# A change to a kernel

A Trainium2 kernel in raw Bass. Each change is traced through the code before it is run; then its result is given, and at the end why.

## The inputs

From the reference program:

~~~python
D_MODEL = 2048
BATCH = 1
SEQ = 256
DEPTH = 2
EPS = 1e-6
N_EVEN = (DEPTH + 1) // 2
N_ODD = DEPTH // 2
D_A = D_MODEL // 2
POOL_WINDOWS = (2, 4, 8, 16)
N_POOL_GROUPS = len(POOL_WINDOWS)
G_A = D_A // N_POOL_GROUPS
D_B = D_MODEL // 2
H_B = 4
DH_B = D_B // H_B
CHUNK = 128
D_IN_AB = D_A + 2 * D_B
D_MIX_AB = D_A + D_B
D_C = D_MODEL
CONV_K = 31
D_FF = ((8 * D_MODEL // 3 + 255) // 256) * 256
kernel_name = "hybrid_pool_sgu_conformer_block"
_drawn_inputs = setup_inputs
def setup_inputs(seed: int = 0) -> dict:
    key = jax.random.key(seed)
    ks = jax.random.split(key, 32)
    f32 = jnp.float32
    nrm = lambda k, shape, scale: (jax.random.normal(k, shape, f32) * scale).astype(f32)
    gain = lambda k, shape: 1.0 + 0.05 * jax.random.normal(k, shape, f32)
    bias = lambda k, shape: 0.02 * jax.random.normal(k, shape, f32)
    NE, NO, L = N_EVEN, N_ODD, DEPTH
    return {
        "x": jax.random.normal(ks[0], (BATCH, SEQ, D_MODEL), f32),
        "ab_norm_pre": gain(ks[1], (NE, D_MODEL)),
        "ab_w_in": nrm(ks[2], (NE, D_MODEL, D_IN_AB), D_MODEL ** -0.5),
        "a_w_group": nrm(ks[3], (NE, N_POOL_GROUPS, G_A, G_A), G_A ** -0.5),
        "a_scale": 0.5 + 0.1 * jax.random.normal(ks[4], (NE, D_A), f32),
        "b_ln_g": gain(ks[5], (NE, D_B)),
        "b_ln_b": bias(ks[6], (NE, D_B)),
        "b_w_s": nrm(ks[7], (NE, H_B, CHUNK, CHUNK), CHUNK ** -0.5),
        "b_b_s": gain(ks[8], (NE, H_B, CHUNK)),
        "ab_w_out": nrm(ks[9], (NE, D_MIX_AB, D_MODEL), D_MIX_AB ** -0.5),
        "ab_norm_post": gain(ks[10], (NE, D_MODEL)),
        "c_norm_pre": gain(ks[11], (NO, D_MODEL)),
        "c_w_pw1": nrm(ks[12], (NO, D_MODEL, 2 * D_C), D_MODEL ** -0.5),
        "c_b_pw1": bias(ks[13], (NO, 2 * D_C)),
        "c_w_dw": nrm(ks[14], (NO, CONV_K, D_C), CONV_K ** -0.5),
        "c_b_dw": bias(ks[15], (NO, D_C)),
        "c_ln_g": gain(ks[16], (NO, D_C)),
        "c_ln_b": bias(ks[17], (NO, D_C)),
        "c_w_pw2": nrm(ks[18], (NO, D_C, D_MODEL), D_C ** -0.5),
        "c_b_pw2": bias(ks[19], (NO, D_MODEL)),
        "c_norm_post": gain(ks[20], (NO, D_MODEL)),
        "f_norm_pre": gain(ks[21], (L, D_MODEL)),
        "f_w_gate": nrm(ks[22], (L, D_MODEL, D_FF), D_MODEL ** -0.5),
        "f_w_up": nrm(ks[23], (L, D_MODEL, D_FF), D_MODEL ** -0.5),
        "f_w_down": nrm(ks[24], (L, D_FF, D_MODEL), D_FF ** -0.5),
        "f_norm_post": gain(ks[25], (L, D_MODEL)),
    }
def setup_inputs(seed=0):
    import zlib
    import numpy as np
    out = dict(_drawn_inputs(seed))
    spreads = {}
    factors = {'b_ln_b': 5.994, 'c_b_pw1': 4.765, 'c_ln_b': 5.033, 'c_b_pw2': 3.196}
    for name, (base, spread) in spreads.items():
        noise = np.random.default_rng([zlib.crc32(name.encode()), seed]).standard_normal(out[name].shape)
        drawn = base * np.exp(spread * noise) if base else spread * noise
        out[name] = __import__('jax').numpy.asarray(drawn.astype(out[name].dtype))
    for name, factor in factors.items():
        out[name] = (out[name] * factor).astype(out[name].dtype)
    return out
~~~

## The kernel

This version passes the check below. Parts that the changes do not touch are left out, as marked.

~~~python
from contextlib import ExitStack
import concourse.bass as bass
import numpy as np
from concourse import mybir
F32 = mybir.dt.float32
F32R = mybir.dt.float32r
ALU = mybir.AluOpType
ACT = mybir.ActivationFunctionType
AX = mybir.AxisListType
P = 128
D = 2048
SEQ = 256
T = SEQ // P
KT = D // P
# ... lines 15 to 25 left out
BANK = 512
FFC = DFF // BANK
# ... lines 28 to 38 left out
RESCALED = ((4, 4), (0, 2), (2, 2))
# ... lines 40 to 45 left out
SUM_BATCHES = ((2, 4), (4, 6), (6, 8), (0, 2))
# ... lines 47 to 52 left out
Q_OUT = 12
Q_F0 = Q_OUT + 8
Q_FF = FFC * KT // 4
Q_DOWN = 2 * FT // 4
Q_PW1 = Q_F0 + Q_FF + Q_DOWN
Q_PW2 = Q_PW1 + CCH
Q_F1 = Q_PW2 + 8
Q_END = Q_F1 + Q_FF + Q_DOWN
Y_LAST = [(Q_OUT + 3, Q_OUT + 7), (Q_F0 + Q_FF + FFC - 1, Q_PW1 - 1), (Q_PW2 + 3, Q_F1 - 1), (Q_F1 + Q_FF + FFC - 1, Q_END - 1)]
# ... lines 62 to 66 left out
Q_POOL0, Q_POOL1 = Q_PW1, Q_PW2 + 1
ASIDE = [q0 + 4 * i for q0 in (Q_F0, Q_F1) for i in range(2, FFC)]
# ... lines 69 to 76 left out
def used_count(q, s):
    return q * 4 + (s + 1)
def aside_by(q, s):
    return sum((at, 3) <= (q, s) for at in ASIDE)
def is_aside(q, s):
    return s == 3 and q in ASIDE
def lo_count(q, s, after_pool=False, asides=0):
    if isinstance(q, int):
        asides = aside_by(q, s)
    return (q - (Q_POOL1 - Q_POOL0 if after_pool else 0)) * 4 + (s + 1 - HALVED - asides)
def y_square(e, t, c):
    at = 2 * t + c if c < 2 else 2 + c + t * (4 if e == 1 else 2)
    return 8 + 16 * e + at
def x_square(b, t, c):
    if b == 0:
        return 4 * t + c
    if b == 2 and t == 0:
        return 8 + 16 * (b - 1) + (6 if c < 2 else 8) + c
    return 8 + 16 * (b - 1) + 8 + 4 * t + c
def by_tile_halves(t, c):
    return 4 * (c // 2) + 2 * t + c % 2
def added(b, t, c):
    if b == 4 and t == 1:
        return 8 * (b - 1) + 4 + c
    return 8 * (b - 1) + (4 * t + c if b % 2 == 0 else by_tile_halves(t, c)) + 1
def turned(b, t, c):
    return 8 * (b - 1) + (4 * t + c if b == 2 else by_tile_halves(t, c)) + 1
def parted(b, t, c):
    return 8 * ((b - 1) // 2) + by_tile_halves(t, c) + 1
def gate_sum(layer, i, c):
    return LAYER_SUMS * layer + sum(len(fast_quads(n)) for n in range(1, i)) + fast_quads(i).index(c) + 1
def down_sum(layer, j, c):
    return LAYER_SUMS * layer + GATE_SUMS + (len(FAST_DOWN[0]) if j else 0) + c - FAST_DOWN[j][0] + 1
def closing(layer, n):
    return CLOSED * layer + n
# ... lines 112 to 118 stand in the diff
    with ExitStack() as ctx:
        sb = lambda name, shape, dt=F32: ctx.enter_context(nc.sbuf_tensor(name, shape, dt))
        row = lambda name, shape, dt=F32: ctx.enter_context(nc.sbuf_tensor(name, shape, dt, align_bytes=ROW))
        sem = lambda name: ctx.enter_context(nc.semaphore(name))
        vecs = sb("vecs", [P, V_ALL])
        ident = sb("ident", [P, P])
        ones = sb("ones", [P, P])
        warm = sb("warm", [P, 1])
        pow_exp = sb("pow_exp", [P, 1])
        y_sums = sb("y_sums", [P, T, 5])
        x_sums = sb("x_sums", [P, T, 5])
        y_var = sb("y_var", [P, T, 2])
        x_var = sb("x_var", [P, T, 2])
        y_rs = sb("y_rs", [P, T])
        x_rs = sb("x_rs", [P, T])
        x = row("x", [P, T, D])
        xT_hi = row("xT_hi", [P, KT, SEQ], F32R)
        xT_lo = row("xT_lo", [P, KT, SEQ], F32R)
        raw = row("raw", [P, 4, UNIT])
        w_hi = row("w_hi", [P, 4, UNIT], F32R)
        w_lo = row("w_lo", [P, 4, UNIT], F32R)
        gpost = row("gpost", [P, D])
        tok = row("tok", [P, D])
        junk = row("junk", [P, 2, BANK], mybir.dt.bfloat16)
        rs_diag = tok[:, 0:T * P].rearrange("p (t n) -> p t n", n=P)
        acc = ctx.enter_context(nc.psum_tensor("acc", [P, 8, BANK], F32))
        with ExitStack() as m:
            mrow = lambda name, shape, dt=F32: m.enter_context(nc.sbuf_tensor(name, shape, dt, align_bytes=ROW))
            xT_raw = mrow("xT_raw", [P, KT, SEQ])
            c_raw = mrow("c_raw", [P, 4, UNIT])
        with ExitStack() as m:
            mb = lambda name, shape, dt=F32: m.enter_context(nc.sbuf_tensor(name, shape, dt))
            mrow = lambda name, shape, dt=F32: m.enter_context(nc.sbuf_tensor(name, shape, dt, align_bytes=ROW))
            mix_hi = mrow("mix_hi", [P, KT, SEQ], F32R)
            mix_lo = mrow("mix_lo", [P, KT, SEQ], F32R)
# ... lines 154 to 164 left out
        with ExitStack() as m:
            mb = lambda name, shape, dt=F32: m.enter_context(nc.sbuf_tensor(name, shape, dt))
            mrow = lambda name, shape, dt=F32: m.enter_context(nc.sbuf_tensor(name, shape, dt, align_bytes=ROW))
            cT_hi = mrow("cT_hi", [P, KT, SEQ], F32R)
            cT_lo = mrow("cT_lo", [P, KT, SEQ], F32R)
            conv = mrow("conv", [P, KT, SEQ])
# ... lines 171 to 180 left out
            taps = mb("taps", [P, KT, TAPS])
# ... lines 182 to 186 left out
        with ExitStack() as m:
            mb = lambda name, shape, dt=F32: m.enter_context(nc.sbuf_tensor(name, shape, dt))
            mrow = lambda name, shape, dt=F32: m.enter_context(nc.sbuf_tensor(name, shape, dt, align_bytes=ROW))
# ... lines 190 to 194 left out
        with ExitStack() as m:
            mrow = lambda name, shape, dt=F32: m.enter_context(nc.sbuf_tensor(name, shape, dt, align_bytes=ROW))
# ... lines 197 to 200 left out
        with ExitStack() as m:
            mrow = lambda name, shape, dt=F32: m.enter_context(nc.sbuf_tensor(name, shape, dt, align_bytes=ROW))
            mrow("under_hidden", [P, 2 * FT, SEQ])
            down_raw_sum = mrow("down_raw_sum", [P, 3 * BANK])
            down_sum_lo = mrow("down_sum_lo", [P, 3 * BANK], F32R)
        with ExitStack() as m:
            mrow = lambda name, shape, dt=F32: m.enter_context(nc.sbuf_tensor(name, shape, dt, align_bytes=ROW))
# ... lines 208 to 211 left out
        hs_hi = xT_hi[:].rearrange("p (a b) n -> p a (b n)", b=2)
# ... lines 213 to 236 left out
        lo_ready = sem("lo_ready")
        lo_ready_pool = sem("lo_ready_pool")
        lo_ready_aside = sem("lo_ready_aside")
        units_used = sem("units_used")
# ... lines 241 to 288 left out
        hid_stored = sem("hid_stored")
        hid_fetched = sem("hid_fetched")
# ... lines 291 to 342 left out
        def wait_sum(eng, t, ready0, count0, q):
            if t == 0:
                eng.wait_ge(ready0, count0)
            else:
                eng.wait_ge(units_used, used_count(q, 3))
# ... lines 348 to 374 left out
        def _(sp):
            def load(q, s):
                sp.dma_start(raw[:, s, :], d_units[q * 4 + s]).then_inc(raw_landed[s], 16)
            def load_xT(n):
                k0, k1 = X_PARTS[n]
                sp.dma_start(xT_raw[:, k0:k1, :], d_xT[:, k0:k1, :]).then_inc(xT_landed[n], 16)
            def load_half(s, h):
                hs = slice(h * BANK, (h + 1) * BANK)
                sp.dma_start(raw[:, s, hs], d_units[s, :, hs]).then_inc(first_landed[2 * s + h], 16)
            load_xT(0)
            sp.dma_start(vecs[:], d_vecs).then_inc(vecs_landed, 16)
            for s in range(HALVED):
                load_half(s, 0)
                load_half(s, 1)
                load_xT(s + 1)
            for s in range(HALVED, 4):
                load(0, s)
            load_xT(3)
            for q in range(1, Q_A + 1):
                for s in range(4):
                    if q == 1 and s < HALVED:
                        sp.wait_ge(first_lo_ready, 2 * s + 2)
                    else:
                        sp.wait_ge(lo_ready, lo_count(q - 1, s))
                    load(q, s)
                if q < 3:
                    load_xT(q + 3)
                if q == 2:
                    sp.dma_start(ident[:], d_ident).then_inc(ident_landed, 16)
            def load_quads(first, end, ready, count):
                with sp.Fori(first, end) as q:
                    for s in range(4):
                        sp.wait_ge(ready, count(q - 1, s))
                        load(q, s)
            def load_quad(q, after_pool, ss=range(4)):
                for s in ss:
                    if is_aside(q - 1, s):
                        sp.wait_ge(lo_ready_aside, aside_by(q - 1, s))
                    else:
                        sp.wait_ge(lo_ready, lo_count(q - 1, s, after_pool))
                    load(q, s)
            def store_hidden(i, layer):
                for t in range(T):
                    sp.wait_ge(hid_turned[t], i + (FFC * layer + 1))
                src = tok[:, DA:].rearrange("p (t n) -> p t n", t=T)
                sp.dma_start(d_hid.rearrange("t p n -> p t n"), src).then_inc(hid_stored, 16)
            def fetch_hidden(i, layer):
                sp.wait_ge(hid_stored, i * 16 + (FFC * layer + 1) * 16)
                if i == FFC - 1:
                    sp.wait_ge(hT_lo_ready, 22 * layer + 20)
                src = d_hid.rearrange("t (i a) (q n) -> q a (t i) n", a=32, n=P)
                for quadrant in range(4):
                    dst = tok[32 * quadrant:32 * (quadrant + 1), 0:DA].rearrange("p (i n) -> p i n", n=P)
                    sp.dma_start(dst, src[quadrant]).then_inc(hid_fetched, 16)
            def load_ffn(layer, q0):
                pool = layer == 1
                for i in range(1, FFC):
                    load_quad(i * 4 + q0, pool, (0, 1))
                    if i > 1:
                        fetch_hidden(i - 2, layer)
                    load_quad(i * 4 + q0, pool, (2, 3))
                    for c in range(1, 4):
# ... lines 437 to 453 stand in the diff
                sp.dma_start(tok[row:row + 1, :], d_bpw2[0:1, :]).then_inc(bpw2_landed, 16)
# ... lines 455 to 461 stand in the diff
                    if t == 1 and c == 0:
                        sp.wait_ge(last_added, 1)
                    else:
                        sp.wait_ge(x_ready, added(4, t, c))
                    sp.dma_start(d_out[t * P:(t + 1) * P, cs], x[:, t, cs]).then_inc(out_stored, 16)
            sp.wait_ge(out_stored, 16 * 4 * T)
        @block.gpsimd
        def _(pool):
            def inv_root(ready, count, out, var, done):
                pool.wait_ge(ready, count)
                nc.gpsimd.tensor_tensor(out, var, pow_exp[:].to_broadcast([P, out.shape[-1]]), ALU.pow).then_inc(done, 1)
            def load_post(e):
                if e:
                    pool.wait_ge(y_gained, 8 * e)
                if e % 2:
                    pool.wait_ge(sum_lo_ready, LAYER_SUMS * (e // 2) + GATE_SUMS)
                pool.dma_start(gpost[:], d_post[e:e + 1, :].to_broadcast([P, D])).then_inc(post_landed, 16)
            def norm_in(b):
                for t in range(T):
                    inv_root(x_var_ready, 2 * b + t + 1, x_rs[:, t:t + 1], x_var[:, t, 1:2], x_rs_ready)
            def split(q, s):
                pool.wait_ge(hi_ready, hi_count(q, s))
                nc.gpsimd.tensor_tensor(w_lo[:, s, :], raw[:, s, :], w_hi[:, s, :],
                                        ALU.subtract).then_inc(lo_ready_pool, 1)
            def split_aside(q0):
                for i in range(2, FFC):
                    q = q0 + 4 * i
                    pool.wait_ge(hi_ready, hi_count(q, 3))
                    nc.gpsimd.tensor_tensor(w_lo[:, 3, :], raw[:, 3, :], w_hi[:, 3, :], ALU.subtract).then_inc(lo_ready_aside, 1)
            def norm_out(e):
                y = [(y_var_ready, 2 * e + t + 1, y_rs[:, t:t + 1], y_var[:, t, 1:2], y_rs_ready) for t in range(T)]
                x_ = [(x_var_ready, 2 * e + t + 3, x_rs[:, t:t + 1], x_var[:, t, 1:2], x_rs_ready) for t in range(T)]
                if e == 1:
# ... lines 495 to 497 left out
                    pool.wait_ge(lo_ready_pool, lo_pool_count(Q_PW1, 0))
                    for s in range(1, 4):
                        split(Q_PW1, s)
# ... lines 501 to 533 left out
            split_aside(Q_F0)
# ... lines 535 to 547 left out
            for c in range(1, CCH):
                for s in range(4):
                    split(Q_PW1 + c, s)
# ... lines 551 to 562 left out
            split_aside(Q_F1)
# ... lines 564 to 566 left out
        def _(act):
# ... lines 568 to 576 left out
            def split(q, s, gain=None):
                act.wait_ge(raw_landed[s], landings(q, s) * 16)
                if not (isinstance(q, int) and q == 0):
                    act.wait_ge(units_used, used_count(q - 1, s))
                scale = 1.0 if gain is None else vecs[:, gain:gain + 1]
                nc.scalar.activation(w_hi[:, s, :], raw[:, s, :], ACT.Copy, scale=scale).then_inc(hi_ready, 1)
# ... lines 583 to 626 left out
            def scale_hi(layer, n, gain):
                act.wait_ge(x_joined, len(RESCALED) * layer + n + 1)
                k0, ks = RESCALED[n]
                for k in range(ks):
# ... lines 631 to 730 left out
            open_ffn(0, 0, Q_F0, V_PRE["f0"])
            def ffn(layer, q0, gain, par, e):
# ... lines 733 to 743 left out
                def hi_hid(i, t):
                    act.wait_ge(hid_fetched, i * 64 + (FFC * layer + 1) * 64)
# ... lines 746 to 750 left out
                    act.wait_ge(raw_sum_ready, n)
                    if n > 1:
                        act.wait_ge(sums_used, n - 1)
                    nc.scalar.activation(sum_hi[:], raw_sum, ACT.Copy).then_inc(sum_hi_ready, 1)
                    if rescale:
                        scale_hi(layer, 2, gain)
                    for s in (2, 3):
                        split(q, s)
                def keep_first(filled, z, dst):
                    act.wait_ge(shared_filled, filled)
                    nc.scalar.activation(dst[:, 0, :], acc[:, shared_bank(z, 0), :], ACT.Copy).then_inc(first_kept, 1)
                def hi_rows(n, dst, src):
                    act.wait_ge(rows_ready, n)
                    nc.scalar.activation(dst, src, ACT.Copy).then_inc(rows_hi_ready, 1)
                rows = (1 + len(SUM_BATCHES)) * layer
                for i in range(1, FFC):
                    q = i * 4 + q0
                    for s in range(4):
                        split(q, s, gain + s if i == 1 else None)
                        if i > 1 and s == 2:
                            hi_hid(i - 2, 0)
                            hi_hid(i - 2, 1)
                    silu(i - 1, 0)
                    silu(i - 1, 1)
                    if i == 1:
                        hi_rows(rows + 1, xs_hi[:], gate_raw_sum.rearrange("p (a c) -> p a c", c=BANK))
                    for c in range(1, 4):
                        if c in fast_quads(i):
                            split_fast(q + c, gate_sum(layer, i, c), gate_raw_sum, i == 1 and c == 2)
                        else:
                            for s in range(4):
                                split(q + c, s)
                                if i == 1 and c == 1 and s == 2:
                                    scale_hi(layer, 1, gain)
# ... lines 785 to 790 stand in the diff
                        q = qd + j * FFC + c
                        if c in FAST_DOWN[j]:
                            split_fast(q, down_sum(layer, j, c), down_raw_sum[:])
                        elif c == FFC - 1:
                            split(q, 0)
                            split(q, 1)
                            keep_first(2 * closing(layer, CLOSED - 2 + j) + 2, z, last_parts if j else first_parts)
                            split(q, 2)
                            split(q, 3)
# ... lines 800 to 805 stand in the diff
                                    hi_hid(FFC - 2, 0)
                                    hi_hid(FFC - 2, 1)
# ... lines 808 to 819 stand in the diff
                            square_y(e, par, 0, (0, 1))
                            square_y(e, par, 1, (0, 1))
            ffn(0, Q_F0, V_PRE["f0"], 1, 1)
            c_gain = V_PRE["c"]
            def spread_rs(b, t):
                act.wait_ge(x_rs_ready, 2 * b + t + 1)
                nc.scalar.activation(rs_diag[:, t, :], ident[:], ACT.Copy, scale=x_rs[:, t:t + 1]).then_inc(rs_diag_ready, 1)
            def hi_xc(t, ks):
                for k in ks:
                    act.wait_ge(x_turned, turned(2, t, k // 4))
                    nc.scalar.activation(xT_hi[:, k, t * P:(t + 1) * P], pairs(turn_bank(2, 1, t, k // 4))[:, k % 4, :], ACT.Copy,
                                         scale=vecs[:, c_gain + k:c_gain + k + 1]).then_inc(xc_hi_ready, 1)
            square_y(1, 1, 0, (2, 3))
            split(Q_PW1, 0)
            square_x(2, 0, (0, 1))
            square_y(1, 1, 1, (2, 3))
            square_x(2, 0, (2, 3))
# ... lines 837 to 850 stand in the diff
                for row in (0, 32):
                    nc.scalar.activation(bias_rows[row:row + 1, :], tok[row:row + 1, :], ACT.Copy).then_inc(bias_hi_ready, 1)
                act.wait_ge(consts_set, 2)
                nc.scalar.activation(ones_r[:], ones[0:64, :], ACT.Copy).then_inc(bias_hi_ready, 1)
            def gate(n):
                act.wait_ge(units_used, used_count(Q_PW1 + n, 3))
                if n >= RING:
                    act.wait_ge(glu_ready, n - RING + 1)
                nc.scalar.activation(sig[:, n % RING, :], acc[:, n % RING, SEQ:2 * SEQ], ACT.Sigmoid,
                                     bias=vecs[:, V_BG + n:V_BG + n + 1]).then_inc(sig_ready, 1)
            def begin_taps(n):
                act.wait_ge(glu_ready, n + 1)
                act.wait_ge(taps_landed, 16)
                if n >= 2:
                    act.wait_ge(conv_ready, n - 1)
                nc.scalar.activation(acc[:, chain_bank(n), 0:SEQ], gated[:, n % RING, 0:SEQ], ACT.Identity, scale=taps[:, n, 0:1],
                                     bias=vecs[:, V_BDW + n:V_BDW + n + 1]).then_inc(taps_begun, 1)
                nc.scalar.activation(acc[:, chain_bank(n), SEQ:2 * SEQ], gated[:, n % RING, 1:1 + SEQ], ACT.Copy,
                                     scale=taps[:, n, 1:2]).then_inc(taps_begun, 1)
            def square_pair(p):
                act.wait_ge(conv_ready, 2 * p + 2)
                if p >= 2:
                    act.wait_ge(sq_added, 2 * max(p - 2, 1))
                nc.scalar.activation(sq[:, p % 2], conv[:, 2 * p:2 * p + 2, :], ACT.Square).then_inc(sq_ready, 1)
            def tap_pair(n, p):
                for i in range(2):
                    j = SINGLE + 2 * p + i
                    if p == 0:
                        if n:
                            act.wait_ge(pair_added, (PAIRED - 1) * n)
                        dst = acc[:, 6, i * SEQ:(i + 1) * SEQ]
                    else:
                        if n:
                            act.wait_ge(pair_added, (PAIRED - 1) * (n - 1) + p)
# ... lines 885 to 888 left out
            for s in range(3):
                split(Q_PW1 + 1, s)
            for n in range(LAST):
                gate(n)
                split(Q_PW1 + n + 1, 3)
                begin_taps(n)
                tap_pair(n, 0)
                split(Q_PW1 + n + 2, 0)
                tap_pair(n, 1)
                tap_pair(n, 2)
                split(Q_PW1 + n + 2, 1)
# ... lines 900 to 905 left out
                split(Q_PW1 + n + 2, 2)
# ... lines 907 to 920 left out
            for k in range(KT):
# ... lines 922 to 928 left out
            hi_c(KT - 1)
# ... lines 930 to 937 left out
            open_ffn(2, 1, Q_F1, V_PRE["f1"])
            ffn(1, Q_F1, V_PRE["f1"], 0, 3)
# ... lines 940 to 945 left out
        def _(dve):
# ... lines 947 to 969 left out
            def split(q, s, gain=None):
                dve.wait_ge(hi_ready, hi_count(q, s))
                if gain is None:
                    ins = nc.vector.tensor_tensor(w_lo[:, s, :], raw[:, s, :], w_hi[:, s, :], ALU.subtract)
                else:
                    ins = nc.vector.scalar_tensor_tensor(w_lo[:, s, :], raw[:, s, :], vecs[:, gain:gain + 1], w_hi[:, s, :],
                                                         ALU.mult, ALU.subtract)
                ins.then_inc(lo_ready, 1)
# ... lines 978 to 1032 left out
            def join_x(layer, n, q, s):
                dve.wait_ge(units_used, used_count(q, s))
                if n == 2:
                    dve.wait_ge(x_scaled, len(RESCALED) * layer + n)
                k0, ks = RESCALED[n]
                nc.vector.tensor_tensor(joined(n), xT_hi[:, k0:k0 + ks, :], xT_lo[:, k0:k0 + ks, :], ALU.add).then_inc(x_joined, 1)
            def scale_lo(layer, n, gain):
                dve.wait_ge(x_joined, len(RESCALED) * layer + n + 1)
                dve.wait_ge(x_scaled_hi, len(RESCALED) * layer + n + 1)
                k0, ks = RESCALED[n]
                for k in range(ks):
# ... lines 1044 to 1169 left out
            dve.wait_ge(units_used, used_count(Q_U + 3, 3))
# ... lines 1171 to 1189 left out
            open_ffn(0, 0, Q_F0, V_PRE["f0"])
            def ffn(layer, q0, gain, par, e):
# ... lines 1192 to 1200 left out
                def lo_hid(i, t):
                    dve.wait_ge(hT_hi_ready, i * 2 + (22 * layer + t + 1))
                    nc.vector.tensor_tensor(by_token(hT_lo, i, t), fetched(t), by_token(hT_hi, i, t),
                                            ALU.subtract).then_inc(hT_lo_ready, 1)
# ... lines 1205 to 1248 left out
                rows = (1 + len(SUM_BATCHES)) * layer
                for i in range(1, FFC):
# ... lines 1251 to 1260 left out
                    if i == 1:
# ... lines 1262 to 1266 left out
                        sum_rows(gate_raw_sum, 3, rows + 1)
                    if i - 1 not in FAST_CHUNKS:
# ... lines 1269 to 1271 left out
                        lo_rows(rows + 1, xs_lo[:], gate_raw_sum.rearrange("p (a c) -> p a c", c=BANK), xs_hi[:])
# ... lines 1273 to 1275 left out
                    if i > 1:
                        lo_hid(i - 2, 0)
                    if 1 in fast:
                        begin_sums(q + 1, gate_sum(layer, i, 1), gate_raw_sum)
                        lo_hid(i - 2, 1)
                        sum_corner(q + 1, gate_raw_sum)
                        end_sums(q + 1, gate_raw_sum)
                    elif i > 1:
                        lo_hid(i - 2, 1)
# ... lines 1285 to 1299 left out
                    if i == 1:
                        join_x(layer, 2, q, 3)
                        dve.wait_ge(rows_lo_ready, rows + 1)
# ... lines 1303 to 1328 left out
                qd = q0 + Q_FF
                def lo_batch(n):
                    a0, a1 = SUM_BATCHES[n]
                    lo_rows(rows + n + 2, hs_lo[:, a0:a1, :],
                            down_raw_sum[:, 0:(a1 - a0) * BANK].rearrange("p (a c) -> p a c", c=BANK), hs_hi[:, a0:a1, :])
                for j in range(2):
                    z = par if j else 1 - par
                    parts_of = last_parts if j else first_parts
                    for c in range(FFC):
                        q = qd + j * FFC + c
                        if c in FAST_DOWN[j]:
                            split_fast(q, down_sum(layer, j, c), down_raw_sum[:], down_sum_lo[:])
                        elif j == 0 and c < len(SUM_BATCHES):
                            a0, a1 = SUM_BATCHES[c]
                            k = 4 * (FAST_DOWN[1][0] + a0)
                            split(q, 0)
                            if c == 0:
                                split(q, 1)
                                split(q, 2)
                            else:
                                lo_batch(c - 1)
                            if c == 1:
                                for t in range(T):
                                    hidden(FFC - 1, t)
                                for t in range(T):
                                    turn_hidden(FFC - 1, t)
                            if c == 0:
                                for h in range(2):
                                    for t in range(T):
                                        wait_sum(dve, t, gu0_ready, FFC + 11 * layer, qd - 1)
                                        close(closing(layer, FFC - 2), par, parts, t, h)
                                    if h == 0:
                                        split(q, 3)
                            dve.wait_ge(hT_lo_ready, 22 * layer + (18 if c < 2 else 20))
                            dve.wait_ge(rows_lo_ready, rows + c + 1)
                            join_rows(down_raw_sum[:], first_tiles(hT_hi, k, a1 - a0), first_tiles(hT_lo, k, a1 - a0), a1 - a0)
                            if c:
                                split(q, 1)
                            sum_rows(down_raw_sum[:], a1 - a0, rows + c + 2)
                            if c:
                                split(q, 2)
                            if c == 1:
# ... lines 1371 to 1379 stand in the diff
                            split(q, 0)
                            split(q, 1)
                            add_parts(closing(layer, CLOSED - 2 + j), z, parts_of)
                            if j:
                                dve.wait_ge(parts_ready, closing(layer, CLOSED))
                                dve.wait_ge(sums_used, down_sum(layer, j, FAST_DOWN[j][-1]))
                                for h in range(2):
                                    fold(z, 1, h)
                                dve.wait_ge(token0_paused, layer + 1)
                                for h in range(2):
                                    fold(z, 0, h)
                            split(q, 2)
                            split(q, 3)
                        else:
# ... lines 1394 to 1399 stand in the diff
                                for h in range(2):
                                    close(closing(layer, CLOSED - 2), 1 - z, first_parts, t, h)
                        if j == 1 and c == 1:
                            gain_y(e, par, 0, (0, 1))
                            gain_y(e, par, 1, (0, 1))
                        if c + 1 in FAST_DOWN[j]:
                            if j == 0 and c + 1 == FAST_DOWN[0][0]:
                                dve.wait_ge(rows_lo_ready, rows + 1 + len(SUM_BATCHES))
                            begin_sums(q + 1, down_sum(layer, j, c + 1), down_raw_sum[:])
                            sum_corner(q + 1, down_raw_sum[:])
                            end_sums(q + 1, down_raw_sum[:])
            ffn(0, Q_F0, V_PRE["f0"], 1, 1)
            c_gain = V_PRE["c"]
            def lo_xc(t, ks):
                for k in ks:
                    if k % 4 == 0:
                        dve.wait_ge(xc_hi_ready, conv_parted(t, k + 3))
                    ts = slice(t * P, (t + 1) * P)
                    nc.vector.scalar_tensor_tensor(xT_lo[:, k, ts], pairs(turn_bank(2, 1, t, k // 4))[:, k % 4, :],
                                                   vecs[:, c_gain + k:c_gain + k + 1], xT_hi[:, k, ts],
                                                   ALU.mult, ALU.subtract).then_inc(xc_lo_ready, 1)
            gain_y(1, 1, 0, (2,))
            mean_square(y_sums, y_var, 0, y_square(1, 0, 3) + 1, y_var_ready)
            gain_y(1, 1, 0, (3,))
            add_y(1, 1, 0, range(4))
            gain_y(1, 1, 1, (2,))
            mean_square(y_sums, y_var, 1, y_square(1, 1, 3) + 1, y_var_ready)
            gain_y(1, 1, 1, (3,))
            add_y(1, 1, 1, (0,))
            mean_square(x_sums, x_var, 0, x_square(2, 0, 3) + 1, x_var_ready)
            add_y(1, 1, 1, (1, 2, 3))
            dve.wait_ge(hi_ready, hi_count(Q_PW1, 0))
            nc.vector.tensor_tensor(w_lo[:, 0, :], raw[:, 0, :], w_hi[:, 0, :], ALU.subtract).then_inc(lo_ready_pool, 1)
            mean_square(x_sums, x_var, 1, x_square(2, 1, 3) + 1, x_var_ready)
            dve.wait_ge(units_used, used_count(Q_PW1 - 1, 3))
            for c in range(4):
                dve.wait_ge(x_rs_ready, 6)
# ... lines 1437 to 1443 stand in the diff
            dve.wait_ge(taps_landed, 16)
            def glu(n):
                dve.wait_ge(sig_ready, n + 1)
                if n >= RING:
                    dve.wait_ge(conv_ready, n - RING + 1)
                nc.vector.scalar_tensor_tensor(gated[:, n % RING, PAD:], acc[:, n % RING, 0:SEQ], vecs[:, V_BA + n:V_BA + n + 1],
                                               sig[:, n % RING, :], ALU.add, ALU.mult).then_inc(glu_ready, 1)
            chain_at = {}
            def chain_step(n, half):
                if (n, half) in chain_at:
                    dve.wait_ge(tap_done, chain_at[n, half])
                else:
                    dve.wait_ge(taps_begun, 2 * n + 2)
                chain_at[None] = chain_at.get(None, 0) + 1
                chain_at[n, half] = chain_at[None]
                return acc[:, chain_bank(n), half * SEQ:(half + 1) * SEQ]
            def single_tap(n, j):
                m = chain_step(n, j % 2)
                out = conv[:, n, :] if j == SINGLE - 2 else m
                nc.vector.scalar_tensor_tensor(out, gated[:, n % RING, j:j + SEQ], taps[:, n, j:j + 1], m,
                                               ALU.mult, ALU.add).then_inc(tap_done, 1)
            def add_tap_pair(n, p):
                dve.wait_ge(pair_ready, PAIRED * n + p + 1)
                if p > 1:
                    dve.wait_ge(pair_added, (PAIRED - 1) * n + p - 1)
                out = pair_sum[:] if p == PAIRED - 1 else acc[:, 6, :]
                nc.vector.tensor_tensor(out, acc[:, 6, :], prod[:, 2 * (p - 1):2 * p, :].rearrange("p i n -> p (i n)"),
                                        ALU.add).then_inc(pair_added, 1)
            def add_pair_sum(n, half):
                dve.wait_ge(pair_added, (PAIRED - 1) * (n + 1))
                m = chain_step(n, half)
                nc.vector.tensor_tensor(m, m, pair_sum[:, half * SEQ:(half + 1) * SEQ], ALU.add).then_inc(tap_done, 1)
            def close_chain(n):
                dve.wait_ge(tap_done, chain_at[n, 0])
# ... lines 1478 to 1541 left out
            for k in range(KT):
                dve.wait_ge(c_centred, k + 1)
                nc.vector.tensor_tensor(conv[:, k, :], conv[:, k, :], acc[:, 6, 0:SEQ], ALU.mult).then_inc(c_normed, 1)
                if k < KT - 2:
# ... lines 1546 to 1550 left out
            lo_c(KT - 2)
            lo_c(KT - 1)
# ... lines 1553 to 1562 left out
            open_ffn(2, 1, Q_F1, V_PRE["f1"])
            ffn(1, Q_F1, V_PRE["f1"], 0, 3)
# ... lines 1565 to 1570 left out
        def _(pe):
            mm = nc.tensor.matmul
            def wait_split(q, s):
                if is_aside(q, s):
                    pe.wait_ge(lo_ready_aside, aside_by(q, s))
                elif isinstance(q, int) and q >= Q_POOL1:
                    pe.wait_ge(lo_ready, lo_count(q, s, True))
                elif isinstance(q, int) and q >= Q_POOL0:
                    pe.wait_ge(lo_ready_pool, lo_pool_count(q, s))
                else:
                    pe.wait_ge(lo_ready, lo_count(q, s))
# ... lines 1582 to 1602 left out
            def quad(q, lhs_hi, lhs_lo, k0, par, start=False, stop=None, before=None, after_pool=False, by_tile=False, resumed=False,
                     before_lo=None):
                order = [(t, s) for t in range(T) for s in range(4)] if by_tile else [(t, s) for s in range(4) for t in range(T)]
                for t, s in order:
                    if before is not None:
                        before(t, s)
                    if t == 0:
                        if after_pool:
                            pe.wait_ge(lo_ready, lo_count(q, s, True))
# ... lines 1612 to 1616 left out
                    if t == T - 1:
                        last.then_inc(units_used, 1)
# ... lines 1619 to 1647 left out
            def open_ffn(q, b, y_par, par, after_pool):
                for t in range(T):
                    for s in range(4):
                        if t == 0 and s == 3:
                            turn_x(b, y_par, 1, (0, 1))
                        if t == 0:
                            if after_pool:
                                pe.wait_ge(lo_ready, lo_count(q, s, True))
# ... lines 1656 to 1660 left out
                        if t == T - 1:
                            last.then_inc(units_used, 1)
# ... lines 1663 to 1673 left out
            for s in range(4):
                pe.wait_ge(xin_lo_ready, min(s, 2) + 1)
                if s >= HALVED:
                    pe.wait_ge(lo_ready, lo_count(Q_V, s))
# ... lines 1678 to 1688 left out
                last.then_inc(units_used, 1)
# ... lines 1690 to 1715 left out
            for c in range(4):
                for s in range(4):
# ... lines 1718 to 1720 left out
                    last.then_inc(units_used, 1)
# ... lines 1722 to 1763 left out
            def fast_pair(q, n, z, hi, lo, k, rows_hi, rows_lo, sum_lo, first, last, pause=False):
# ... lines 1765 to 1773 left out
                product(shared_bank(z, 3), *s1, *b[0][1], start=first, stop=last).then_inc(units_used, 1)
                wait_split(q, 1)
                product(private_bank(z, 0, 0), *a12, *b[1][0], resumed=pause)
                product(private_bank(z, 0, 1), *s4, *b[1][1], resumed=pause).then_inc(units_used, 1)
# ... lines 1778 to 1781 left out
            def plain_units(q, ss, hi, lo, k0, z, stop=None, pause=None, resumed=False):
                for s in ss:
                    wait_split(q, s)
                    for t in range(T):
                        last = unit_by_token(s, hi, lo, k0 + s, z, t, False, s == 3 and (stop is not None or pause == t),
                                             resumed=resumed)
                        if t == T - 1:
                            last.then_inc(units_used, 1)
                        elif stop is not None and s == 3:
                            last.then_inc(stop, 1)
            def ffn(layer, q0, b, y_par, par):
# ... lines 1793 to 1795 left out
                rows = (1 + len(SUM_BATCHES)) * layer
                for i in range(1, FFC):
# ... lines 1798 to 1809 left out
                    for c in range(1, 4):
# ... lines 1811 to 1814 left out
                        if c in fast:
                            pe.wait_ge(rows_lo_ready, rows + 1)
# ... lines 1817 to 1821 left out
                qd = q0 + Q_FF
                pe.wait_ge(parts_ready, closing(layer, FFC - 1))
                for j in range(2):
                    z = par if j else 1 - par
                    fast = FAST_DOWN[j]
                    for c in range(FFC):
                        q = qd + j * FFC + c
# ... lines 1829 to 1838 left out
                        if c in fast:
                            a = c - FAST_DOWN[1][0]
                            pe.wait_ge(rows_lo_ready, rows + 2 + [a0 <= a < a1 for a0, a1 in SUM_BATCHES].index(True))
                            fast_pair(q, down_sum(layer, j, c), z, hT_hi, hT_lo, 4 * c, hs_hi[:, a, :], hs_lo[:, a, :],
# ... lines 1843 to 1848 left out
                        else:
                            def last_unit(t, n, paused=False):
# ... lines 1851 to 1855 left out
                                if t:
                                    last.then_inc(units_used, 1)
# ... lines 1858 to 1869 left out
            ffn(0, Q_F0, 1, 0, 1)
# ... lines 1871 to 1879 left out
            for c in range(CCH):
                if c >= RING:
                    pe.wait_ge(glu_ready, c - RING + 1)
                for s in range(4):
                    pe.wait_ge(lo_ready_pool, lo_pool_count(Q_PW1 + c, s))
                    for kk in range(4):
# ... lines 1886 to 1888 left out
                        for half in range(2):
                            last = block_by_channel(s, (2 * kk + half) * P, k, c % RING, half, k == 0, k == KT - 1)
                    last.then_inc(units_used, 1)
# ... lines 1892 to 1938 left out
            ffn(1, Q_F1, 3, 1, 0)
# ... lines 1940 to 1951 left out
def weight_units(ab_w_in, a_w_group, b_w_s, ab_w_out, c_w_pw1, c_w_pw2, f_w_gate, f_w_up, f_w_down):
# ... lines 1953 to 1958 left out
    def ffn(i):
        gate_up = np.concatenate([by_k(f_w_gate[i], BANK), by_k(f_w_up[i], BANK)], axis=3)
        later = gate_up[1:].reshape(FFC - 1, 4, 4, P, UNIT)[:, list(TILE_ORDER)]
        gate_up = np.concatenate([gate_up[:1], later.reshape(FFC - 1, KT, P, UNIT)])
# ... lines 1963 to 1965 left out
    pw1 = c_w_pw1[0].reshape(KT // 4, 4, P, 2, CCH, P).transpose(4, 0, 2, 1, 3, 5)
# ... lines 1967 to 1970 left out
def kernel(x, ab_norm_pre, ab_w_in, a_w_group, a_scale, b_ln_g, b_ln_b, b_w_s, b_b_s, ab_w_out, ab_norm_post,
# ... lines 1972 to 1979 left out
    arrays = {
        "x": np.asarray(x)[0],
        "xT": np.asarray(x)[0].reshape(SEQ, KT, P).transpose(2, 1, 0),
# ... lines 1983 to 1985 left out
        "taps": np.asarray(c_w_dw)[0].reshape(TAPS, KT, P).transpose(2, 1, 0),
# ... lines 1987 to 1997 left out
    hid = nc.dram_tensor("hid_turned_blocks", (T, P, BANK), F32, kind="Internal").ap()
# ... lines 1999 to 2001 left out
~~~

## The check

Each version is built for the chip and then run in the instruction-level simulator with its race detector on. The run must end, and the outputs must be finite and agree with the reference within bounds. A version can fail by a data race, a semaphore race, a deadlock, NaN or inf, wrong values, a read of memory that it has not written, or a refusal by the build. The simulator fills memory that was never written with NaN and refuses most reads of bytes that still belong to an earlier tile.

## Change 1, to the kernel above

~~~diff
--- before.py
+++ after.py
@@ -112,7 +112,7 @@
 def closed_count(layer, n):
     return 4 * ((CLOSED - 1) * layer + n)
 def conv_parted(t, k):
-    return KT * (k // 8) + 8 * t + k % 8 + 1
+    return 8 * (k // 4) + 4 * t + k % 4 + 1
 def lo_pool_count(q, s):
     return (q - Q_POOL0) * 4 + (s + 1)
 def trunk(nc, d_x, d_xT, d_consts, d_units, d_vecs, d_taps, d_ident, d_bs, d_lng, d_lnb, d_bpw2, d_post, d_hid, d_out):
@@ -437,17 +437,19 @@
                         load_quad(i * 4 + (q0 + c), pool)
                     store_hidden(i - 1, layer)
                 qd = q0 + Q_FF
-                load_quad(qd, pool, (0, 1))
+                load_quad(qd, pool)
+                load_quad(qd + 1, pool, (0,))
                 fetch_hidden(FFC - 2, layer)
-                load_quad(qd, pool, (2, 3))
-                load_quad(qd + 1, pool)
+                load_quad(qd + 1, pool, (1, 2, 3))
                 load_quad(qd + 2, pool, (0,))
                 store_hidden(FFC - 1, layer)
                 load_quad(qd + 2, pool, (1, 2, 3))
+                load_quad(qd + 3, pool, (0, 1))
                 fetch_hidden(FFC - 1, layer)
+                load_quad(qd + 3, pool, (2, 3))
             load_quads(Q_A + 1, Q_F0 + 4, lo_ready, lo_count)
             load_ffn(0, Q_F0)
-            load_quads(Q_F0 + Q_FF + 3, Q_POOL0 + 1, lo_ready, lambda q, s: lo_count(q, s, False, len(ASIDE) // 2))
+            load_quads(Q_F0 + Q_FF + 4, Q_POOL0 + 1, lo_ready, lambda q, s: lo_count(q, s, False, len(ASIDE) // 2))
             sp.wait_ge(x_turned, 16)
             sp.dma_start(taps[:], d_taps).then_inc(taps_landed, 16)
             for row in (0, 32):
@@ -455,7 +457,7 @@
             load_quads(Q_POOL0 + 1, Q_POOL1 + 1, lo_ready_pool, lo_pool_count)
             load_quads(Q_POOL1 + 1, Q_F1 + 4, lo_ready, lambda q, s: lo_count(q, s, True, len(ASIDE) // 2))
             load_ffn(1, Q_F1)
-            load_quads(Q_F1 + Q_FF + 3, Q_END, lo_ready, lambda q, s: lo_count(q, s, True, len(ASIDE)))
+            load_quads(Q_F1 + Q_FF + 4, Q_END, lo_ready, lambda q, s: lo_count(q, s, True, len(ASIDE)))
             for t in range(T):
                 for c in (1, 2, 0, 3) if t else range(4):
                     cs = slice(c * BANK, (c + 1) * BANK)
@@ -785,6 +787,11 @@
                     if i in FAST_CHUNKS:
                         keep_first(2 * closing(layer, i - 1) + 1, par if i % 2 == 0 else 1 - par, parts)
                 qd = q0 + Q_FF
+                def hi_batch(n):
+                    a0, a1 = SUM_BATCHES[n]
+                    act.wait_ge(units_used, used_count(qd - 1, 3))
+                    hi_rows(rows + n + 2, hs_hi[:, a0:a1, :],
+                            down_raw_sum[:, 0:(a1 - a0) * BANK].rearrange("p (a c) -> p a c", c=BANK))
                 for j in range(2):
                     z = par if j else 1 - par
                     for c in range(FFC):
@@ -800,6 +807,8 @@
                         else:
                             for s in range(4):
                                 split(q, s)
+                                if j == 0 and s == 0 and 0 < c < len(SUM_BATCHES):
+                                    hi_batch(c - 1)
                                 if j == 0 and c == 1 and s == 1:
                                     for t in range(T):
                                         act.wait_ge(hid_turned[t], FFC * layer + FFC)
@@ -808,12 +817,9 @@
                         if j == 0 and c == 0:
                             silu(FFC - 1, 0)
                             silu(FFC - 1, 1)
-                        if j == 0 and c < len(SUM_BATCHES):
-                            a0, a1 = SUM_BATCHES[c]
-                            act.wait_ge(units_used, used_count(qd - 1, 3))
-                            hi_rows(rows + c + 2, hs_hi[:, a0:a1, :],
-                                    down_raw_sum[:, 0:(a1 - a0) * BANK].rearrange("p (a c) -> p a c", c=BANK))
-                        if j == 0 and c == 2:
+                        if j == 0 and c == len(SUM_BATCHES) - 1:
+                            hi_batch(c)
+                        if j == 0 and c == 3:
                             hi_hid(FFC - 1, 0)
                             hi_hid(FFC - 1, 1)
                         if j == 1 and c == 1:
@@ -837,14 +843,17 @@
             square_x(2, 1, (0,))
             spread_rs(2, 0)
             square_x(2, 1, (1, 2, 3))
-            hi_xc(0, range(8))
+            hi_xc(0, range(4))
             split(Q_PW1, 1)
-            hi_xc(1, range(8))
+            hi_xc(1, range(4))
+            hi_xc(0, range(4, 8))
+            hi_xc(1, range(4, 8))
+            split(Q_PW1, 2)
             hi_xc(0, range(8, 12))
-            split(Q_PW1, 2)
+            hi_xc(1, range(8, 12))
+            split(Q_PW1, 3)
             hi_xc(0, range(12, 16))
-            hi_xc(1, range(8, 16))
-            split(Q_PW1, 3)
+            hi_xc(1, range(12, 16))
             def split_bias():
                 act.wait_ge(bpw2_landed, 32)
                 act.wait_ge(bias_cleared, 1)
@@ -1371,9 +1380,6 @@
                                 dve.wait_ge(sums_used, gate_sum(layer, FFC - 1, 3))
                                 lo_hid(FFC - 2, 0)
                                 lo_hid(FFC - 2, 1)
-                            if c == 3:
-                                lo_hid(FFC - 1, 0)
-                                lo_hid(FFC - 1, 1)
                             if c:
                                 split(q, 3)
                         elif c == FFC - 1:
@@ -1394,6 +1400,9 @@
                             split_quad(q)
                         if j == 0 and c == len(SUM_BATCHES) - 1:
                             lo_batch(c)
+                        if j == 0 and c == len(SUM_BATCHES):
+                            lo_hid(FFC - 1, 0)
+                            lo_hid(FFC - 1, 1)
                         if j == 1 and c == 0:
                             for t in range(T):
                                 wait_sum(dve, t, y0_ready, 2 * e + 1, qd + FFC - 1)
@@ -1437,7 +1446,7 @@
                 dve.wait_ge(x_ready, added(2, 1, c))
                 nc.vector.tensor_scalar(normed_rows(c), x[:, 1, c * BANK:(c + 1) * BANK], x_rs[:, 1:2], None,
                                         ALU.mult).then_inc(rows_normed, 1)
-            for ks in (range(8), range(8, 16)):
+            for ks in [range(k, k + 4) for k in range(0, KT, 4)]:
                 for t in range(T):
                     lo_xc(t, ks)
             dve.wait_ge(consts_set, 3)
~~~

### Trace

1. Hunks in order.
 - `conv_parted`: new index formula, the count used on `xc_hi_ready` (and perhaps elsewhere).
 - SP `load_ffn` tail: `fetch_hidden(FFC - 2)` moves behind unit (qd+1, 0). `fetch_hidden(FFC - 1)` moves into quad qd+3, which now loads here. Touches `raw`, `tok`, `d_hid`.
 - Two `load_quads` ranges start at +4 instead of +3.
 - ACT down loop: new `hi_batch`, issued one quad later behind split 0. `hi_hid(FFC - 1)` moves from c==2 to c==3.
 - ACT `hi_xc`: order by fours, with splits 1, 2, 3 of Q_PW1 between.
 - DVE: `lo_hid(FFC - 1)` moves from inside c==3 to the end of c==4.
 - DVE `lo_xc`: groups of four.

2. Constants. D_FF: 16384//3 = 5461, rounded to 22·256 = 5632, so FFC = 11. Q_FF = 11·16/4 = 44 and Q_DOWN = 22. Asides are q0+8 … q0+40, nine per layer. None is qd−1 = q0+43 or later, so `load_quad` at qd … qd+3 always waits on `lo_ready`.

3. Is every quad loaded once? SP loads qd: 0–3; qd+1: 0, then 1–3; qd+2: 0, then 1–3; qd+3: 0,1, then 2,3. The loop resumes at qd+4. In layer 0 it passes 9 asides and in layer 1 it passes 18. Both agree with `aside_by` past the gate quads, so there is no gap or duplicate, and the `raw_landed` numbering keeps its order.

4. `hi_xc` order against the formula. ACT issues (t0, k0–3), (t1, k0–3), (t0, k4–7), (t1, k4–7), (t0, 8–11), (t1, 8–11), (t0, 12–15), (t1, 12–15). The increment for t=1, k=0 is the 5th: 0+4+0+1 = 5. For t=0, k=4 it is 8+0+0+1 = 9. For t=1, k=15 it is 24+4+3+1 = 32. DVE waits at k%4==0 for `conv_parted(t, k + 3)`: t=0,k=0 gives 4; t=1,k=8 gives 16+4+4 = 24. All four ACT reads of that bank are then complete, so DVE and ACT do not read one PSUM bank at once. The Trainium skill's PSUM page makes even two reads by two engines collide, so this wait matters, and it is right.

5. DVE `lo_xc` issues in that same order, groups of four with t inside. A consumer counting `xc_lo_ready` by `conv_parted` sees the same numbering. The list comprehension gives range(0,4), range(4,8), range(8,12), range(12,16).

6. Could ACT block on a turn that needs it? `hi_xc(1, range(4))` waits turned(2,1,0) = 8+4+0+1 = 13, meaning all four t=0 turns plus one of t=1. Previously ACT had handled t=0, k0–7 before that point; now only k0–3. If the t=1,c=0 turn reused the bank of t=0,c=1 it would stall. Each turn is four 128-column fp32 blocks, exactly one bank, and there are eight turns for eight banks. The `turn_bank` body is left out; no printed line shows a reuse.

7. Can PW1's first product overwrite a bank still being read? Channel c=0 writes `acc[:, 0]`. If its k=0 wait is `conv_parted(1, 0)`, it now means 5 rather than 9. Then bank 0 must hold t0, c=0. The wait (lines 1886–1888) and `turn_bank` are left out, so this stays an open risk rather than a finding. Channels 1 and up come after all k of channel 0 and are clear.

8. Splits of Q_PW1: still ACT order 1, 2, 3, so `hi_ready` numbering holds. Their inputs need `used_count(Q_PW1 - 1, s)`, which no `hi_xc` affects. Pool's `split(Q_PW1, s)` waits on them in that order.

9. `hi_batch` by hand, layer 0.
 - c=0: ACT splits 0–3, then silu. DVE splits, closes, joins rows after `rows_lo_ready` ≥ rows+1, and `sum_rows` publishes rows+2.
 - c=1: ACT split(qd+1,0) needs `units_used` for (qd,0). PE runs that after `parts_ready`, which DVE's `add_parts` in the i=10 trip, before the down loop, supplies. No batch is needed there.
 - ACT `hi_batch(0)` then waits rows+2. DVE split(qd+1,0), then `lo_batch(0)`. DVE asks for no later split of that quad before `lo_batch`, so no cycle arises.
 - c=2 and c=3 repeat: `hi_batch(1)` after split 0 waits rows+3, published at DVE c=1; `hi_batch(2)` waits rows+4.
 - After c=3: `hi_batch(3)` waits rows+5, which DVE publishes before its split 2. ACT's splits 2 and 3 come first. DVE's closing `lo_batch(3)` follows.

10. Is `down_raw_sum` overwritten while ACT reads it? At c=1 DVE waits `rows_lo_ready` ≥ rows+c+1 before `join_rows`, and `lo_batch` follows the ACT copy. At c=3, `begin_sums` for quad 4 waits rows+1+4. `hs_hi` lies on `xT_hi`; `hi_batch` keeps `act.wait_ge(units_used, used_count(qd - 1, 3))`.

11. Chunk 9. ACT `hi_hid(9)` after split(qd+1,1) needs load (qd+1,1), behind fetch 9 on SP. Fetch 9 needs only `hid_stored` for chunk 9, stored in the i=10 trip. ACT also waits `hid_turned` 11, from DVE `turn_hidden(10)`, issued after `lo_batch(0)` and before DVE split 1. No cycle. The old content of `tok[:, 0:DA]` was last read by `turn_hidden(9)`, earlier on DVE than split(qd,0), for which load (qd+1,0) waits.

12. Chunk 10. Fetch 10 waits `hT_lo_ready` ≥ 20, done at DVE c=1, and store 10. Its predecessors, loads (qd+3, 0/1), need (qd+2, 0/1) splits. ACT `hi_hid(10)` follows all splits of qd+3, whose units 2,3 are loaded after the fetch; SP does not wait on ACT there. DVE `lo_hid(10)` comes after quad 4's work; ACT's chunk-10 part comes before quad 4. `join_rows` needs only 18 or 20, so nothing between wants 22. Chunk 10 is c=10 for the PE, much later.

13. Does store 10 overwrite `d_hid` while fetch 9 reads it? Store 10 waits `hid_turned`, and follows load (qd+2,0), which waits lo (qd+1,0). Neither shows `hid_fetched`. The DMA page does not order DMAs across engines. In the earlier text the same printed waits held; the earlier order had load (qd+1,0) behind fetch 9, so its landing came after. Now it precedes. Four loads still separate fetch from store. Whether `hidden` or `turn_hidden` waits on the fetch is left out, so this remains a risk.

14. Weighing. The rewritten counts match their issue orders exactly, every wait in the down tail has a producer that does not depend on it, and buffers are guarded. Riskiest access: `lo_xc` reading the bank ACT reads, closed by `dve.wait_ge(xc_hi_ready, conv_parted(t, k + 3))`. What remains is a possible race on `d_hid` or bank 0, both resting on unseen lines. The forecast is a pass.

Verdict before the run: it passes the check (chance of passing: 75 in 100).

### Result

The version failed with a data race.

~~~text
RaceCondition: Single-core race (core 0)
WRITE(hid_turned_blocks) without proper synchronization with prior op READ(hid_turned_blocks) that updates hid_fetched to 592, but this WRITE only waited on hid_fetched >= 576. Both are SDMA packets (numbered per (queue, engine) ring, over the whole run, in the order their producers registered them): prior is packets on HWDGE queue of SP (qSPDynamicHW) engines 0,1,2,3,4,5,6,7,8,9,10,11,12,13,14,15 (#317 on engine 0); current is packets on HWDGE queue of SP (qSPDynamicHW) engines 0,1,2,3,4,5,6,7,8,9,10,11,12,13,14,15 (#325 on engine 0): the two DMAs spray these bytes over their engines differen [cut]
Prior Instruction I-553 :  SP DMACopy wait:S[hid_stored]>=160 out=[dt.float32@tok_set:[[2048, 32], [128, 8], [1, 128]]] in=[dt.float32@hid_turned_blocks_set:[[512, 32], [16384, 8], [1, 128]]] queue=qSPDynamicHW mode=Copy oob_is_err=True cce_op=AluOpType.bypass single_packet=False ant_dge_precooked=True  update:S[hid_fetched]+=16
Current Instruction I-567 :  SP DMACopy wait:S[hid_turned1]>=11 out=[dt.float32@hid_turned_blocks_set:[[512, 128], [65536, 2], [1, 512]]] in=[dt.float32@tok_set+1024:[[2048, 128], [512, 2], [1, 512]]] queue=qSPDynamicHW mode=Copy oob_is_err=True cce_op=AluOpType.bypass single_packet=False ant_dge_precooked=True  update:S[hid_stored]+=16
~~~

## Trying a fix

Step 13 found it. Prior I-553 is layer 0's `fetch_hidden(FFC - 2)`, `hid_stored` 160, first quadrant 576 to 592; current I-567 is `store_hidden(FFC - 1)`. The message is cut. The moved fetch is the fault; SP must await all four increments before both layers' store.

~~~diff
--- before.py
+++ after.py
@@ -443,4 +443,5 @@
                 load_quad(qd + 1, pool, (1, 2, 3))
                 load_quad(qd + 2, pool, (0,))
+                sp.wait_ge(hid_fetched, (FFC * layer + FFC - 1) * 64)
                 store_hidden(FFC - 1, layer)
                 load_quad(qd + 2, pool, (1, 2, 3))
~~~

The wait asks for 640 in layer 0 and 1344 in layer 1, exactly the total of all fetches up to chunk 9, so every read of `d_hid` has ended before the store. Those DMAs are already issued and need nothing further from SP, so no cycle arises. Fetch 10 increments after the wait. The hidden risk is bank 0 at the first PW1 product, where `conv_parted(1, 0)` fell from 9 to 5. Chance of passing: 77 in 100.

The patched version passed the check.

The pass confirms that the wait closes the race on `d_hid`; the patched version was not run on a chip. It cures the fault, holding SP's store and later loads until fetch 9 lands. "SP must await all four increments" is too strong: storing behind load (qd+2,1) would also order it, through the landing of (qd+1,1). The forecast's bank 0 risk guessed at left-out lines 1886–1888.

## Why change 1 failed

The rule that decides the case is the DMA page's: within one queue of one engine, a later descriptor's completion proves that earlier ones have finished reading, and nothing is ordered across engines. Before the change, load (qd+1,0) followed fetch 9, and load (qd+2,0), ahead of the store, waited for that unit's split. That landing protected the reads, as did those of (qd,2) and (qd,3), which loads (qd+1,2) and (qd+1,3) waited for. After the change all three loads are issued before the fetch, and a chip could fetch chunk 10's values into chunk 9.

The trace in hindsight. Step 13 found the very pair, noting that load (qd+1,0) "Now it precedes" the fetch, then left it as a risk, and step 14 declared "buffers are guarded". The comfort "Four loads still separate fetch from store" was never tested: SP issues those loads, but no wait before the store requires any of them to land.

The printed code pointed to the finding. The `hid_fetched` wait that is printed, in `hi_hid`, comes for chunk 9 only after `act.wait_ge(hid_turned[t], FFC * layer + FFC)`, the same count the store waits for. DVE's `lo_hid(FFC - 2, 0)` likewise stands behind `turn_hidden(FFC - 1, t)`. Neither can order the fetch before the store. Issue order then remains, and it does not order DMAs whose bytes are spread differently over the engines.

The bank 0 suspicion of step 7 concerns lines the patch leaves alone; the patched version passed the check, so no run shows a fault there.

To carry over. When a DMA that reads a DRAM buffer is moved later among loads on its queue, list which later load's completion, or which wait on its own semaphore, precedes the next store into that buffer. A later load's completion serves when the load runs on every ring that the read used. With neither, queue order suffices only where the same ring reads and later writes each byte. Loads merely issued in between order nothing.
